# A change to a kernel

A Trainium2 kernel in Tile. Each change is traced through the code before it is run; then its result is given, and at the end why.

## The inputs

From the reference program:

~~~python
D_MODEL = 1024
BATCH = 1
SEQ = 512
DEPTH = 1
FOURIER_GROUPS = 4
FOURIER_WIDTH = D_MODEL // 2
FOURIER_GROUP_DIM = FOURIER_WIDTH // FOURIER_GROUPS
MLA_HEADS = 8
QK_NOPE_DIM = 64
QK_ROPE_DIM = 32
V_HEAD_DIM = (D_MODEL // 2) // MLA_HEADS
Q_LORA_RANK = 384
KV_LORA_RANK = 256
Q_BLOCK = 128
ROPE_THETA = 10000.0
D_FF = 2816
NORM_EPS = 1e-6
N_ADA = 9
W_IN_COLS = FOURIER_WIDTH + Q_LORA_RANK + KV_LORA_RANK + QK_ROPE_DIM + 2 * D_MODEL
SPLIT_1 = FOURIER_WIDTH
SPLIT_2 = SPLIT_1 + Q_LORA_RANK
SPLIT_3 = SPLIT_2 + KV_LORA_RANK
SPLIT_4 = SPLIT_3 + QK_ROPE_DIM
kernel_name = "hybrid_fourier_mla_macaron_adaln_encoder"
_drawn_inputs = setup_inputs
def setup_inputs(seed: int = 0) -> dict:
    key = jax.random.key(seed)
    ks = jax.random.split(key, 24)
    f32 = jnp.float32
    def w(k, shape, fan_in, gain=1.0):
        return (jax.random.normal(k, shape, f32) * (gain * fan_in ** -0.5)).astype(f32)
    def gain(k, shape):
        return 1.0 + 0.02 * jax.random.normal(k, shape, f32)
    L, D = DEPTH, D_MODEL
    x = jax.random.normal(ks[0], (BATCH, SEQ, D), f32)
    c = jax.random.normal(ks[1], (BATCH, D), f32)
    offs = jax.random.randint(ks[2], (BATCH, 1), 0, 1024, dtype=jnp.int32)
    positions = (offs + jnp.arange(SEQ, dtype=jnp.int32)[None, :]).astype(jnp.int32)
    return {
        "x": x,
        "c": c,
        "positions": positions,
        "ada_w": w(ks[3], (L, D, N_ADA * D), D, 0.2),
        "ada_b": 0.02 * jax.random.normal(ks[4], (L, N_ADA * D), f32),
        "ffn1_norm": gain(ks[5], (L, D)),
        "ffn1_w_gate": w(ks[6], (L, D, D_FF), D),
        "ffn1_w_up": w(ks[7], (L, D, D_FF), D),
        "ffn1_w_down": w(ks[8], (L, D_FF, D), D_FF),
        "mix_norm": gain(ks[9], (L, D)),
        "w_in": w(ks[10], (L, D, W_IN_COLS), D),
        "q_norm": gain(ks[11], (L, Q_LORA_RANK)),
        "w_q_up": w(ks[12], (L, Q_LORA_RANK, MLA_HEADS * (QK_NOPE_DIM + QK_ROPE_DIM)), Q_LORA_RANK),
        "kv_norm": gain(ks[13], (L, KV_LORA_RANK)),
        "w_kv_up": w(ks[14], (L, KV_LORA_RANK, MLA_HEADS * (QK_NOPE_DIM + V_HEAD_DIM)), KV_LORA_RANK),
        "w_fourier_out": w(ks[15], (L, FOURIER_WIDTH, D), FOURIER_WIDTH),
        "w_mla_out": w(ks[16], (L, MLA_HEADS * V_HEAD_DIM, D), MLA_HEADS * V_HEAD_DIM),
        "w_out": w(ks[17], (L, D, D), D),
        "ffn2_norm": gain(ks[18], (L, D)),
        "ffn2_w_gate": w(ks[19], (L, D, D_FF), D),
        "ffn2_w_up": w(ks[20], (L, D, D_FF), D),
        "ffn2_w_down": w(ks[21], (L, D_FF, D), D_FF),
        "final_norm": gain(ks[22], (D,)),
    }
def setup_inputs(seed=0):
    import zlib
    import numpy as np
    out = dict(_drawn_inputs(seed))
    spreads = {}
    factors = {'ada_b': 4.585,
     'ffn1_norm': 8.0,
     'mix_norm': 8.0,
     'q_norm': 8.0,
     'w_q_up': 8.0,
     'kv_norm': 8.0,
     'w_kv_up': 5.728,
     'w_mla_out': 5.274,
     'ffn2_norm': 64.0,
     'final_norm': 8.194}
    for name, (base, spread) in spreads.items():
        noise = np.random.default_rng([zlib.crc32(name.encode()), seed]).standard_normal(out[name].shape)
        drawn = base * np.exp(spread * noise) if base else spread * noise
        out[name] = __import__('jax').numpy.asarray(drawn.astype(out[name].dtype))
    for name, factor in factors.items():
        out[name] = (out[name] * factor).astype(out[name].dtype)
    return out
~~~

## The kernel

This version passes the check below. Lines that stand in the diff are not repeated here, as marked.

~~~python
from contextlib import ExitStack
import numpy as np
import concourse.bass as bass
import concourse.tile as tile
from concourse import mybir
from concourse.masks import make_identity
from concourse._compat import with_exitstack
F32 = mybir.dt.float32
F32R = mybir.dt.float32r
I32 = mybir.dt.int32
AF = mybir.ActivationFunctionType
ALU = mybir.AluOpType
AX = mybir.AxisListType
PSUM = bass.MemoryType.PSUM
P = 128
D = 1024
S = 512
HALF = S // 2
DFF = 2816
NF = DFF // P
NC = D // P
NADA = 9
HEADS = 8
NOPE, ROPE, VD = 64, 32, 64
QR, KVR = 384, 256
FW = 512
NG = FW // P
EPS = 1e-6
# ... lines 29 to 34 stand in the diff
    c1 = 6.28125
    c2 = float(np.float32(np.floor((two_pi - c1) * 2.0**20) / 2.0**20))
    c3 = float(np.float32(two_pi - c1 - c2 + 2.4492935982947064e-16))
    d = float(np.remainder(np.longdouble(2.0**13), np.longdouble("6.28318530717958647692528676655900577")))
    e = float(np.remainder(np.longdouble(2.0**22), np.longdouble("6.28318530717958647692528676655900577")))
    d = d - two_pi if d > np.pi else d
    e = e - two_pi if e > np.pi else e
    d1, e1 = np.round(d * 1024) / 1024, np.round(e * 1024) / 1024
    return (c1, c2, c3), (d1, d - d1), (e1, e - e1)
@with_exitstack
def encoder_layer(ctx: ExitStack, tc: tile.TileContext, a: dict):
# ... lines 46 to 59 stand in the diff
    def slot32():
        return flex.tile([P, 2, S], F32, tag="f", name=nm("g"))
    def fetch(src, n):
# ... lines 63 to 77 stand in the diff
        nc.tensor.matmul(out, lhsT=ll, rhs=rh, start=False, stop=last)
# ... lines 79 to 106 stand in the diff
        nc.vector.scalar_tensor_tensor(raw, raw, 1.0, cb, op0=ALU.mult, op1=ALU.mult,
                                       accum_out=mod[:, j:j + 1])
        nc.vector.tensor_add(mod[:, j:j + 1], mod[:, j:j + 1], cols["ada_b"][:, j:j + 1])
    def mod_of(block, c=None):
        return mod[:, block * NC:(block + 1) * NC] if c is None else mod[:, block * NC + c:block * NC + c + 1]
    G = {k: const.tile([P, NC], F32, name="G" + k) for k in ("1", "2", "3")}
    gate = {k: const.tile([P, NC], F32, name="gate" + k) for k in ("1", "3")}
    def make_G(key, norm, sc, c):
        nc.vector.scalar_tensor_tensor(G[key][:, c:c + 1], mod_of(sc, c), 1.0, cols[norm][:, c:c + 1],
# ... lines 116 to 122 stand in the diff
        nc.vector.tensor_scalar(ms[:, :nt], tot[:, :nt], 1.0 / n, EPS, op0=ALU.mult, op1=ALU.add)
        r = tmp.tile([P, 4], F32, tag="r", name=nm("r"))
        nc.gpsimd.tensor_tensor(r[:, :nt], ms[:, :nt], nhalf[:, :nt], op=ALU.pow)
# ... lines 126 to 132 stand in the diff
        def __init__(self, width):
            self.acc = tmp.tile([P, S], F32, tag="ssum", name=nm("ssum"))
            self.width, self.n = width, 0
        def add(self, src):
            w = self.width
            if self.n == 0:
                nc.scalar.activation(self.acc[:, :w], src, AF.Square)
            else:
                sq = tmp.tile([P, S], F32, tag="sq", name=nm("sq"))
# ... lines 142 to 176 stand in the diff
                for m in range(NC):
                    dh, dl = unit(wd[m, :, f0:f0 + nk, :], nk * P)
                    out = pbank()
                    for k in range(nk):
                        ks = slice(k * P, (k + 1) * P)
                        mm3(out, dh[:, ks], dl[:, ks], act[k][:, 0], act[k][:, 1], k == 0, k == nk - 1)
                    nc.vector.scalar_tensor_tensor(xs(m), out, gate[gk][:, m:m + 1], xs(m),
                                                   op0=ALU.mult, op1=ALU.add)
            else:
                units = []
                for m in range(0, NC, 2):
                    raw = wpool.tile([P, SLOT], F32, tag="raw", name=nm("raw"))
                    for j in range(2):
                        nc.sync.dma_start(raw[:, j * nk * P:(j + 1) * nk * P], wd[m + j, :, f0:f0 + nk, :])
                    units.append(split(raw, 2 * nk * P))
                for lo, hi in halves:
                    ssq = SumSq(hi - lo)
                    for m in range(NC):
                        dh, dl = units[m // 2]
                        out = pbank()
                        for k in range(nk):
                            ks = slice(((m % 2) * nk + k) * P, ((m % 2) * nk + k + 1) * P)
                            mm3(out[:, :hi - lo], dh[:, ks], dl[:, ks], act[k][:, 0, lo:hi], act[k][:, 1, lo:hi],
                                k == 0, k == nk - 1)
                        nc.vector.scalar_tensor_tensor(xs(m, lo, hi), out[:, :hi - lo], gate[gk][:, m:m + 1],
                                                       xs(m, lo, hi), op0=ALU.mult, op1=ALU.add)
                        ssq.add(xs(m, lo, hi))
                    after(lo, hi, ssq)
            f0 += nk
# ... lines 206 to 321 stand in the diff
        nc.vector.tensor_add(eo[:, :HALF], t[:, :HALF], t[:, HALF:])
        nc.vector.tensor_sub(eo[:, HALF:], t[:, :HALF], t[:, HALF:])
# ... lines 324 to 339 stand in the diff
                rs = slice(s * HALF + j * P, s * HALF + (j + 1) * P)
                mm3(p[:, j * HALF:(j + 1) * HALF], uf[g][:, 0, rs], uf[g][:, 1, rs], csh[:, :HALF], csl[:, :HALF],
# ... lines 342 to 354 stand in the diff
        pv = po.rearrange("p (s m) -> p s m", s=2)
# ... lines 356 to 443 stand in the diff
        out = pbank()
        for k in range(4):
            ks = slice(k * P, (k + 1) * P)
            mm3(out, wh[:, ks], wl[:, ks], oat[k][:, 0], oat[k][:, 1], k == 0, k == 3)
        t = tmp.tile([P, S], F32, tag="sg", name=nm("yb"))
        nc.vector.tensor_mul(t, out, gb[m // 2][:, m % 2])
        nc.gpsimd.tensor_add(t, t, ya(m))
# ... lines 451 to 457 stand in the diff
        for k in range(4):
            ks = slice(k * P, (k + 1) * P)
            mm3(out, wh[:, ks], wl[:, ks], ym[k][:, 0], ym[k][:, 1], k == 0, k == 3)
        nc.vector.scalar_tensor_tensor(xs(m), out, mod_of(G2, m), xs(m), op0=ALU.mult, op1=ALU.add)
    units = []
    for m in range(0, NC, 2):
        raw = wpool.tile([P, SLOT], F32, tag="raw", name=nm("raw"))
        for j in range(2):
            nc.sync.dma_start(raw[:, j * 4 * P:(j + 1) * 4 * P], a["wout"][m + j, :, 4:8, :])
        units.append(split(raw, SLOT))
    h3 = [slot() for _ in range(NC)]
    for lo, hi in halves:
        ssq = SumSq(hi - lo)
        for m in range(NC):
            wh, wl = units[m // 2]
            out = pbank()
            for k in range(4):
                ks = slice(((m % 2) * 4 + k) * P, ((m % 2) * 4 + k + 1) * P)
                mm3(out[:, :hi - lo], wh[:, ks], wl[:, ks], ym[4 + k][:, 0, lo:hi], ym[4 + k][:, 1, lo:hi],
                    k == 0, k == 3)
# ... lines 478 to 485 stand in the diff
        for m in range(NC):
            t = tmp.tile([P, S], F32, tag="t", name=nm("fin"))
# ... lines 488 to 494 stand in the diff
    return np.ascontiguousarray(w.reshape(k // P, P, m // P, P).transpose(2, 1, 0, 3))
def _chunks(v):
    return np.ascontiguousarray(v.reshape(-1, P).T)
def _constants():
    f32 = np.float32
    row = np.arange(P) % 64
    i = (np.arange(P) % 16).astype(f32)
    freq = (f32(1) / np.power(10000.0, (i * f32(2) / f32(ROPE)).astype(np.float64)).astype(f32)).astype(f32)
    phase = np.where(row < 32, f32(np.pi / 2), f32(0)).astype(f32)
    sgn = np.where((row >= 32) & (row < 48), f32(-1), f32(1)).astype(f32)
    smat = (np.arange(64)[:, None] % 32 == np.arange(P)[None, :] % 32).astype(f32)
    n = np.arange(P)
    ang = 2 * np.pi * ((n[:, None] * n[None, :]) % P) / P
    cs = np.concatenate([np.cos(ang), np.sin(ang)], axis=1).astype(f32)
    td = np.zeros((2, P, 4, HALF))
    for s in range(2):
        for j in range(2):
            t = j * P + np.arange(P)[:, None]
            k = 2 * np.arange(HALF)[None, :] + s
            ang = 2 * np.pi * ((t * k) % S) / S
            td[s, :, 2 * j] = np.cos(ang) / 256
            td[s, :, 2 * j + 1] = -np.sin(ang) / 256
    return freq, phase, sgn, smat, cs, td.reshape(2, P, 4 * HALF).astype(f32)
def kernel(**inputs):
    import concourse.bacc as bacc
    from concourse.bass_utils import run_bass_kernel_spmd
    v = {k: np.asarray(t) for k, t in inputs.items()}
    freq, phase, sgn, smat, cs, td = _constants()
    s1, s2, s3, s4 = FW, FW + QR, FW + QR + KVR, FW + QR + KVR + ROPE
    rot = np.arange(s3, s4)
    swap = np.concatenate([rot[16:], rot[:16]])
    rope = np.concatenate([rot, swap])
    win_cols = np.concatenate([rope, rope, np.arange(s2, s3), np.arange(s1, s2), np.arange(0, s1),
                               np.arange(s4, s4 + 2 * D)])
    q_cols, k_cols, v_cols = [], [], []
    for h in range(HEADS):
        q0, k0 = h * (NOPE + ROPE), h * (NOPE + VD)
        nope = np.arange(q0, q0 + NOPE)
        r = np.arange(q0 + NOPE, q0 + NOPE + ROPE)
        r = np.concatenate([r, r[16:], r[:16]])
        q_cols += [nope, r] if h % 2 == 0 else [r, nope]
        k_cols.append(np.arange(k0, k0 + NOPE))
        v_cols.append(np.arange(k0 + NOPE, k0 + NOPE + VD))
    q_cols, k_cols, v_cols = map(np.concatenate, (q_cols, k_cols, v_cols))
    small = np.concatenate([
        _chunks(v["ada_b"][0]), _chunks(v["ffn1_norm"][0]), _chunks(v["mix_norm"][0]), _chunks(v["ffn2_norm"][0]),
        _chunks(v["final_norm"]), _chunks(v["q_norm"][0]), _chunks(v["kv_norm"][0]),
        freq[:, None], phase[:, None], sgn[:, None]], axis=1)
    arrays = {
        "small": small,
        "c": v["c"],
        "positions": v["positions"],
        "xT": v["x"][0].T,
# ... lines 548 to 553 stand in the diff
        "wv": v["w_kv_up"][0][:, v_cols].reshape(2, P, HEADS * VD).transpose(1, 0, 2),
        "wfo": _units(v["w_fourier_out"][0]),
        "wmo": _units(v["w_mla_out"][0]),
        "wout": _units(v["w_out"][0]),
        "smat": smat, "cs": cs, "td": td,
    }
    arrays = {f"in_{k}": np.ascontiguousarray(t) for k, t in arrays.items()}
    nc = bacc.Bacc("TRN2", target_bir_lowering=False, num_devices=1)
    args = {}
    for k, t in arrays.items():
        args[k[3:]] = nc.dram_tensor(k, t.shape, mybir.dt.from_np(t.dtype), kind="ExternalInput").ap()
    args["out"] = nc.dram_tensor("out_y", (D, S), F32, kind="ExternalOutput").ap()
    args["xd"] = nc.dram_tensor("x_kept", (NC // 2, P, 2, S), F32, kind="Internal").ap()
    with tile.TileContext(nc) as tc:
        encoder_layer(tc, args)
    r = run_bass_kernel_spmd(nc, [arrays], core_ids=[0])
    return np.ascontiguousarray(np.asarray(r.results[0]["out_y"]).T)[None]
~~~

## The check

Each version is built for the chip and then run in the instruction-level simulator with its race detector on. The run must end, and the outputs must be finite and agree with the reference within bounds. A version can fail by a data race, a semaphore race, a deadlock, NaN or inf, wrong values, a read of memory that it has not written, or a refusal by the build. The simulator fills memory that was never written with NaN and refuses most reads of bytes that still belong to an earlier tile. Tile gives a tile its slot at its first write; tiles of one tag take their slots in the order in which the code first writes them, while other ready work may be reordered; a deadlock over slots is found when the kernel is built. The race detector takes semaphore waits and drains, with what follows from them, as order. Queue order serves between TensorE's matmuls and transposes, except in the row-tile case below; on another engine it does not order a compute instruction's write after an earlier compute instruction's read, whatever the distance. It also counts as data races, when nothing orders them, two engines on one PSUM bank and 32-partition quadrant, reads included; two matmuls from different row tiles of one tiling mode into one bank and quadrant; and two Pool instructions in which different Q7 cores both read or both write the same 16 partitions, the cores being counted from each operand's start partition. A wait on an engine's compute instruction covers its earlier compute instructions. Most reads of SBUF or PSUM bytes last written under another tensor's name are refused, padding included.

## Change 1, to the kernel above

~~~diff
--- before.py
+++ after.py
@@ -29,6 +29,8 @@
 SM_SCALE = float((NOPE + ROPE) ** -0.5)
 PARTS = (6, 6, 6, 4)
 SLOT = 1024
+NSLOT = 31
+LEAD = 3
 SH1, SC1, G1, SH2, SC2, G2, SH3, SC3, G3 = range(9)
 def _two_pi_parts():
     two_pi = 6.283185307179586476925286766559
@@ -46,14 +48,14 @@
     nc = tc.nc
     const = ctx.enter_context(tc.tile_pool(name="const", bufs=1))
     wpool = ctx.enter_context(tc.tile_pool(name="wpool", bufs=4))
-    flex = ctx.enter_context(tc.tile_pool(name="flex", bufs=28))
+    flex = ctx.enter_context(tc.tile_pool(name="flex", bufs=NSLOT))
     tmp = ctx.enter_context(tc.tile_pool(name="tmp", bufs=2))
     ps = ctx.enter_context(tc.tile_pool(name="ps", bufs=4, space=PSUM))
     count = [0]
     def nm(base):
         count[0] += 1
         return f"{base}_{count[0]}"
-    def pbank(tag="mm", bufs=4):
+    def pbank(tag="mm", bufs=6):
         return ps.tile([P, S], F32, tag=tag, name=nm("ps_" + tag), bufs=bufs)
     def slot():
         return flex.tile([P, 2, S], F32R, tag="f", name=nm("f"))
@@ -63,15 +65,14 @@
         raw = wpool.tile([P, SLOT], F32, tag="raw", name=nm("raw"))
         nc.sync.dma_start(raw[:, :n], src)
         return raw
-    def split(raw, n, hi=None, lo=None):
-        if hi is None:
-            hi = wpool.tile([P, SLOT], F32R, tag="hi", name=nm("hi"), bufs=5)
-            lo = wpool.tile([P, SLOT], F32R, tag="lo", name=nm("lo"), bufs=5)
+    def split(raw, n, engine=nc.vector):
+        hi = wpool.tile([P, SLOT], F32R, tag="hi", name=nm("hi"), bufs=5)
+        lo = wpool.tile([P, SLOT], F32R, tag="lo", name=nm("lo"), bufs=5)
         nc.scalar.copy(hi[:, :n], raw[:, :n])
-        nc.vector.tensor_sub(lo[:, :n], raw[:, :n], hi[:, :n].bitcast(F32))
+        engine.tensor_sub(lo[:, :n], raw[:, :n], hi[:, :n].bitcast(F32))
         return hi, lo
-    def unit(src, n):
-        return split(fetch(src, n), n)
+    def unit(src, n, engine=nc.vector):
+        return split(fetch(src, n), n, engine)
     def mm3(out, lh, ll, rh, rl, first, last):
         nc.tensor.matmul(out, lhsT=lh, rhs=rh, start=first, stop=False)
         nc.tensor.matmul(out, lhsT=lh, rhs=rl, start=False, stop=False)
@@ -79,28 +80,32 @@
     def split_to(hi, lo, src):
         nc.scalar.copy(hi, src)
         nc.vector.tensor_sub(lo, src, hi.bitcast(F32))
+    x = [slot32() for _ in range(NC // 2)]
+    def xs(c, lo=0, hi=S):
+        return x[c // 2][:, c % 2, lo:hi]
+    for i in range(NC // 2):
+        nc.sync.dma_start(x[i], a["xT"][2 * i * P:2 * (i + 1) * P, :].rearrange("(c p) t -> p c t", p=P))
     small = const.tile([P, a["small"].shape[1]], F32, name="small")
-    nc.sync.dma_start(small, a["small"])
+    nc.gpsimd.dma_start(small, a["small"])
     o = 0
     cols = {}
     for name, n in (("ada_b", 72), ("n1", 8), ("nm", 8), ("n2", 8), ("nf", 8), ("qn", 3), ("kvn", 2),
                     ("freq", 1), ("phase", 1), ("sgn", 1)):
         cols[name] = small[:, o:o + n]
         o += n
-    cb = const.tile([P, D], F32, name="cb")
+    cb = slot32().rearrange("p c t -> p (c t)")
     nc.sync.dma_start(cb, a["c"].broadcast_to([P, D]))
-    nc.scalar.activation(cb, cb, AF.Silu)
-    x = [slot32() for _ in range(NC // 2)]
-    def xs(c, lo=0, hi=S):
-        return x[c // 2][:, c % 2, lo:hi]
-    for i in range(NC // 2):
-        nc.sync.dma_start(x[i], a["xT"][2 * i * P:2 * (i + 1) * P, :].rearrange("(c p) t -> p c t", p=P))
+    smat = const.tile([64, P], F32, name="smat")
+    nc.gpsimd.dma_start(smat, a["smat"])
+    with_pos = tmp.tile([P, S], I32, tag="sg", name="pos_i")
+    nc.gpsimd.dma_start(with_pos, a["positions"].broadcast_to([P, S]))
     ident = const.tile([P, P], F32, name="ident")
     make_identity(nc, ident)
     ones = const.tile([P, P], F32, name="ones")
     nc.gpsimd.memset(ones, 1.0)
     nhalf = const.tile([P, 4], F32, name="nhalf")
     nc.gpsimd.memset(nhalf, -0.5)
+    nc.scalar.activation(cb, cb, AF.Silu)
     mod = const.tile([P, 72], F32, name="mod")
     def ada(j):
         raw = fetch(a["ada_w"][j], D)
@@ -116,7 +121,7 @@
                                        op0=ALU.add, op1=ALU.mult)
     def inv_rms(sq, n, width):
         nt = width // P
-        tot = pbank("aux", 1)
+        tot = pbank("aux", 2)
         for t in range(nt):
             nc.tensor.matmul(tot[:, t:t + 1], lhsT=sq[:, t * P:(t + 1) * P], rhs=ones[:, 0:1], start=True, stop=True)
         ms = tmp.tile([P, 4], F32, tag="ms", name=nm("ms"))
@@ -126,7 +131,7 @@
         dg = tmp.tile([P, S], F32, tag="dg", name=nm("dg"), bufs=1)
         for t in range(nt):
             nc.vector.tensor_scalar_mul(dg[:, t * P:(t + 1) * P], ident, r[:, t:t + 1])
-        R = pbank("aux2", 1)
+        R = pbank("aux", 2)
         nc.tensor.matmul(R[:, :width], lhsT=ones, rhs=dg[:, :width], start=True, stop=True)
         return R[:, :width]
     class SumSq:
@@ -142,35 +147,53 @@
                 nc.scalar.activation(sq[:, :w], src, AF.Square)
                 nc.vector.tensor_add(self.acc[:, :w], self.acc[:, :w], sq[:, :w])
             self.n += 1
+    def make_hc(h, c, lo, hi, R, key, sh):
+        w = hi - lo
+        t = tmp.tile([P, S], F32, tag="t", name=nm("t"))
+        nc.vector.scalar_tensor_tensor(t[:, :w], xs(c, lo, hi), G[key][:, c:c + 1], R, op0=ALU.mult, op1=ALU.mult)
+        nc.scalar.activation(h[c][:, 0, lo:hi], t[:, :w], AF.Identity, bias=mod_of(sh, c))
+        nc.vector.scalar_tensor_tensor(h[c][:, 1, lo:hi], t[:, :w], mod_of(sh, c), h[c][:, 0, lo:hi].bitcast(F32),
+                                       op0=ALU.add, op1=ALU.subtract)
     def make_h(h, lo, hi, ssq, key, sh):
         R = inv_rms(ssq.acc, D, hi - lo)
-        w = hi - lo
         for c in range(NC):
-            t = tmp.tile([P, S], F32, tag="t", name=nm("t"))
-            nc.vector.tensor_mul(t[:, :w], xs(c, lo, hi), R)
-            nc.scalar.activation(t[:, :w], t[:, :w], AF.Identity, bias=mod_of(sh, c), scale=G[key][:, c:c + 1])
-            split_to(h[c][:, 0, lo:hi], h[c][:, 1, lo:hi], t[:, :w])
+            make_hc(h, c, lo, hi, R, key, sh)
     halves = ((0, HALF), (HALF, S))
-    def ffn(h, wg, wu, wd, gk, background, after):
+    def ffn(h, wg, wu, wd, gk, lead, background, after):
+        def hidden(pg, pu):
+            sg = tmp.tile([P, S], F32, tag="sg", name=nm("sg"))
+            nc.scalar.activation(sg, pg, AF.Silu)
+            nc.vector.tensor_mul(sg, pu, sg)
+            s = slot()
+            split_to(s[:, 0], s[:, 1], sg)
+            return s
+        def products(f, w, out, lo, hi):
+            for c in range(NC):
+                cs = slice(c * P, (c + 1) * P)
+                mm3(out[:, lo:hi], w[0][:, cs], w[1][:, cs], h[c][:, 0, lo:hi], h[c][:, 1, lo:hi],
+                    c == 0, c == NC - 1)
         f0 = 0
         for pi, nk in enumerate(PARTS):
             act = []
-            for f in range(f0, f0 + nk):
-                gh, gl = unit(wg[f], D)
-                uh, ul = unit(wu[f], D)
+            f = f0
+            if pi == 0 and lead is not None:
+                act += [hidden(*p) for p in lead()]
+                f += LEAD
+            elif pi == 0:
+                w = [unit(t[i], D) for i in range(2) for t in (wg, wu)]
+                out = [pbank() for _ in w]
+                for lo, hi in halves:
+                    for i in range(4):
+                        products(f + i // 2, w[i], out[i], lo, hi)
+                for i in range(2):
+                    act.append(hidden(*out[2 * i:2 * i + 2]))
+                f += 2
+            for f in range(f, f0 + nk):
+                g, u = unit(wg[f], D), unit(wu[f], D)
                 pg, pu = pbank(), pbank()
-                for lo, hi in (halves if f == 0 else ((0, S),)):
-                    for w_h, w_l, out in ((gh, gl, pg), (uh, ul, pu)):
-                        for c in range(NC):
-                            cs = slice(c * P, (c + 1) * P)
-                            mm3(out[:, lo:hi], w_h[:, cs], w_l[:, cs], h[c][:, 0, lo:hi], h[c][:, 1, lo:hi],
-                                c == 0, c == NC - 1)
-                sg = tmp.tile([P, S], F32, tag="sg", name=nm("sg"))
-                nc.scalar.activation(sg, pg, AF.Silu)
-                nc.vector.tensor_mul(sg, pu, sg)
-                s = slot()
-                split_to(s[:, 0], s[:, 1], sg)
-                act.append(s)
+                products(f, g, pg, 0, S)
+                products(f, u, pu, 0, S)
+                act.append(hidden(pg, pu))
                 background()
             last = pi == len(PARTS) - 1
             if not last:
@@ -206,116 +229,133 @@
     ssq = SumSq(S)
     for c in range(NC):
         ssq.add(xs(c))
-    for c in range(NC):
-        ada(SC1 * NC + c)
-        ada(SH1 * NC + c)
-        make_G("1", "n1", SC1, c)
     h1 = [slot() for _ in range(NC)]
-    make_h(h1, 0, S, ssq, "1", SH1)
-    todo = [G1 * NC + c for c in range(NC)] + [b * NC + c for c in range(NC) for b in (SC2, SH2)] + \
-        [b * NC + c for b in (G2, SC3, SH3, G3) for c in range(NC)]
-    done = [0]
-    def background(n=2):
-        for _ in range(n):
-            if done[0] == len(todo):
-                return
-            j = todo[done[0]]
-            ada(j)
-            done[0] += 1
-            b, c = divmod(j, NC)
+    R1 = inv_rms(ssq.acc, D, S)
+    def lead():
+        out = [pbank() for _ in range(2 * LEAD)]
+        for c in range(NC):
+            ada(SC1 * NC + c)
+            ada(SH1 * NC + c)
+            raw = fetch(a["lead"][c], 2 * LEAD * P)
+            make_G("1", "n1", SC1, c)
+            make_hc(h1, c, 0, S, R1, "1", SH1)
+            wh, wl = split(raw, 2 * LEAD * P, engine=nc.gpsimd)
+            for i in range(2 * LEAD):
+                ms = slice(i * P, (i + 1) * P)
+                mm3(out[i], wh[:, ms], wl[:, ms], h1[c][:, 0], h1[c][:, 1], c == 0, c == NC - 1)
+        return [out[2 * i:2 * i + 2] for i in range(LEAD)]
+    half_pair = slot32()
+    tq = [half_pair[:, 0], half_pair[:, 1]]
+    table = const.tile([P, S], F32, name="table")
+    def rope_tables():
+        (c1, c2, c3), (d1, d2), (e1, e2) = _two_pi_parts()
+        M0, M13, M22 = 1.5 * 2.0**23, 1.5 * 2.0**36, 1.5 * 2.0**45
+        V = nc.vector
+        ang, s1, s2 = slot32(), slot32(), slot32()
+        A, B, C, E, F, H = ang[:, 0], ang[:, 1], s1[:, 0], s1[:, 1], s2[:, 0], s2[:, 1]
+        V.tensor_copy(A, with_pos)
+        V.tensor_scalar_mul(A, A, cols["freq"])
+        V.tensor_scalar(B, A, M13, M13, op0=ALU.add, op1=ALU.subtract)
+        yield
+        V.tensor_sub(A, A, B)
+        V.tensor_scalar(C, B, M22, M22, op0=ALU.add, op1=ALU.subtract)
+        V.tensor_sub(B, B, C)
+        yield
+        V.tensor_scalar_mul(E, B, d2 * 2.0**-13)
+        V.scalar_tensor_tensor(F, B, d1 * 2.0**-13, A, op0=ALU.mult, op1=ALU.add)
+        V.scalar_tensor_tensor(A, C, e1 * 2.0**-22, F, op0=ALU.mult, op1=ALU.add)
+        yield
+        V.scalar_tensor_tensor(B, C, e2 * 2.0**-22, E, op0=ALU.mult, op1=ALU.add)
+        V.tensor_scalar(C, A, float(1.0 / (2 * np.pi)), M0, op0=ALU.mult, op1=ALU.add)
+        V.tensor_scalar(E, C, M0, None, op0=ALU.subtract)
+        yield
+        V.scalar_tensor_tensor(F, E, -c1, A, op0=ALU.mult, op1=ALU.add)
+        V.scalar_tensor_tensor(A, E, -c2, F, op0=ALU.mult, op1=ALU.add)
+        V.scalar_tensor_tensor(F, E, -c3, A, op0=ALU.mult, op1=ALU.add)
+        yield
+        V.tensor_add(A, F, B)
+        V.tensor_scalar(C, A, cols["phase"], None, op0=ALU.add)
+        V.tensor_scalar(E, C, float(np.pi), float(-2 * np.pi), op0=ALU.is_gt, op1=ALU.mult)
+        yield
+        V.tensor_add(F, C, E)
+        V.tensor_scalar(H, F, 3.1415925, -3.1415925, op0=ALU.min, op1=ALU.max)
+        nc.scalar.activation(table, H, AF.Sin, scale=cols["sgn"])
+        yield
+        nc.gpsimd.memset(tq[0][0:64], SM_SCALE)
+        nc.gpsimd.memset(tq[1][64:128], SM_SCALE)
+        V.tensor_scalar_mul(tq[0][64:128], table[64:128], SM_SCALE)
+        V.tensor_scalar_mul(tq[1][0:64], table[0:64], SM_SCALE)
+        yield
+    def later_ada():
+        for b, c in [(G1, c) for c in range(NC)] + [(b, c) for c in range(NC) for b in (SC2, SH2)] + \
+                [(b, c) for b in (G2, SC3, SH3, G3) for c in range(NC)]:
+            ada(b * NC + c)
             if b in (SC2, SC3):
                 make_G("2" if b == SC2 else "3", "nm" if b == SC2 else "n2", b, c)
             if b in (G1, G3):
                 k = "1" if b == G1 else "3"
                 nc.vector.tensor_scalar_mul(gate[k][:, c:c + 1], mod_of(b, c), 0.5)
+            yield
+    ada_steps, rope_steps = later_ada(), rope_tables()
+    calls = [0]
+    def background():
+        calls[0] += 1
+        next(ada_steps, None)
+        next(ada_steps, None)
+        if calls[0] >= 6:
+            next(rope_steps, None)
     h2 = [slot() for _ in range(NC)]
-    ffn(h1, a["wg1"], a["wu1"], a["wd1"], "1", background,
+    ffn(h1, a["wg1"], a["wu1"], a["wd1"], "1", lead, background,
         lambda lo, hi, ssq: make_h(h2, lo, hi, ssq, "2", SH2))
     xd = a["xd"]
     for i in range(NC // 2):
-        nc.sync.dma_start(xd[i], x[i])
-    table = const.tile([P, S], F32, name="table")
-    tq = [const.tile([P, S], F32, name=f"tq{i}") for i in range(2)]
-    with_pos = tmp.tile([P, S], I32, tag="sg", name="pos_i")
-    nc.gpsimd.dma_start(with_pos, a["positions"].broadcast_to([P, S]))
-    ang = slot32()
-    s1, s2 = slot32(), slot32()
-    (c1, c2, c3), (d1, d2), (e1, e2) = _two_pi_parts()
-    M0, M13, M22 = 1.5 * 2.0**23, 1.5 * 2.0**36, 1.5 * 2.0**45
-    V = nc.vector
-    A, B = ang[:, 0], ang[:, 1]
-    C, E = s1[:, 0], s1[:, 1]
-    F, H = s2[:, 0], s2[:, 1]
-    V.tensor_copy(A, with_pos)
-    V.tensor_scalar_mul(A, A, cols["freq"])
-    V.tensor_scalar(B, A, M13, M13, op0=ALU.add, op1=ALU.subtract)
-    V.tensor_sub(A, A, B)
-    V.tensor_scalar(C, B, M22, M22, op0=ALU.add, op1=ALU.subtract)
-    V.tensor_sub(B, B, C)
-    V.tensor_scalar_mul(E, B, d2 * 2.0**-13)
-    V.scalar_tensor_tensor(F, B, d1 * 2.0**-13, A, op0=ALU.mult, op1=ALU.add)
-    V.scalar_tensor_tensor(A, C, e1 * 2.0**-22, F, op0=ALU.mult, op1=ALU.add)
-    V.scalar_tensor_tensor(B, C, e2 * 2.0**-22, E, op0=ALU.mult, op1=ALU.add)
-    V.tensor_scalar(C, A, float(1.0 / (2 * np.pi)), M0, op0=ALU.mult, op1=ALU.add)
-    V.tensor_scalar(E, C, M0, None, op0=ALU.subtract)
-    V.scalar_tensor_tensor(F, E, -c1, A, op0=ALU.mult, op1=ALU.add)
-    V.scalar_tensor_tensor(A, E, -c2, F, op0=ALU.mult, op1=ALU.add)
-    V.scalar_tensor_tensor(F, E, -c3, A, op0=ALU.mult, op1=ALU.add)
-    V.tensor_add(A, F, B)
-    V.tensor_scalar(C, A, cols["phase"], None, op0=ALU.add)
-    V.tensor_scalar(E, C, float(np.pi), float(-2 * np.pi), op0=ALU.is_gt, op1=ALU.mult)
-    V.tensor_add(F, C, E)
-    V.tensor_scalar(H, F, 3.1415925, -3.1415925, op0=ALU.min, op1=ALU.max)
-    nc.scalar.activation(table, H, AF.Sin, scale=cols["sgn"])
-    V.tensor_scalar_mul(tq[0][64:128], table[64:128], SM_SCALE)
-    V.tensor_scalar_mul(tq[1][0:64], table[0:64], SM_SCALE)
-    nc.gpsimd.memset(tq[0][0:64], SM_SCALE)
-    nc.gpsimd.memset(tq[1][64:128], SM_SCALE)
-    smat = const.tile([64, P], F32, name="smat")
-    nc.sync.dma_start(smat, a["smat"])
-    chunk_i = [0]
-    def in_chunk(first=False):
-        wh, wl = unit(a["win"][chunk_i[0]], D)
-        chunk_i[0] += 1
-        out = pbank()
-        for lo, hi in (halves if first else ((0, S),)):
-            for c in range(NC):
-                cs = slice(c * P, (c + 1) * P)
-                mm3(out[:, lo:hi], wh[:, cs], wl[:, cs], h2[c][:, 0, lo:hi], h2[c][:, 1, lo:hi], c == 0, c == NC - 1)
+        nc.gpsimd.dma_start(xd[i], x[i])
+    def in_weights(i):
+        return unit(a["win"][i], D)
+    def in_products(w, out, lo, hi):
+        for c in range(NC):
+            cs = slice(c * P, (c + 1) * P)
+            mm3(out[:, lo:hi], w[0][:, cs], w[1][:, cs], h2[c][:, 0, lo:hi], h2[c][:, 1, lo:hi], c == 0, c == NC - 1)
+    def in_chunk(i):
+        w, out = in_weights(i), pbank()
+        in_products(w, out, 0, S)
         return out
-    KH = [const.tile([P, S], F32R, name=f"KH{i}") for i in range(2)]
-    KL = [const.tile([P, S], F32R, name=f"KL{i}") for i in range(2)]
-    pk = in_chunk(True)
+    I_KV, I_Q, I_U, I_GA, I_GB = 1, 3, 6, 10, 18
+    w4 = [in_weights(i) for i in range(4)]
+    o4 = [pbank() for _ in w4]
+    for lo, hi in halves:
+        for w, out in zip(w4, o4):
+            in_products(w, out, lo, hi)
+    K = [slot() for _ in range(2)]
     kt = tmp.tile([P, S], F32, tag="sg", name="kt")
-    nc.vector.tensor_mul(kt[0:64], pk[0:64], table[0:64])
-    pkr = pbank()
-    nc.tensor.matmul(pkr, lhsT=smat, rhs=kt[0:64], start=True, stop=True)
-    split_to(KH[0][64:128], KL[0][64:128], pkr[64:128])
-    split_to(KH[1][0:64], KL[1][0:64], pkr[0:64])
-    def latent(n, rank, norm):
-        raw = []
-        sq = SumSq(S)
-        for i in range(n):
-            p = in_chunk()
-            t = slot32()
-            nc.scalar.copy(t[:, 0], p)
-            sq.add(t[:, 0])
-            raw.append(t)
+    nc.vector.tensor_mul(kt[0:64], o4[0][0:64], table[0:64])
+    lat = []
+    kv_sq, q_sq = SumSq(S), SumSq(S)
+    def keep(p, sq):
+        t = slot32()
+        nc.scalar.copy(t[:, 0], p)
+        sq.add(t[:, 0])
+        lat.append(t)
+    keep(o4[1], kv_sq)
+    keep(o4[2], kv_sq)
+    keep(o4[3], q_sq)
+    keep(in_chunk(I_Q + 1), q_sq)
+    def latent(ts, sq, rank, norm):
         R = inv_rms(sq.acc, rank, S)
-        out = []
-        for i in range(n):
-            t = raw[i]
+        for i, t in enumerate(ts):
             nc.vector.scalar_tensor_tensor(t[:, 1], t[:, 0], cols[norm][:, i:i + 1], R, op0=ALU.mult, op1=ALU.mult)
             s = slot()
             split_to(s[:, 0], s[:, 1], t[:, 1])
-            out.append(s)
-        return out
-    kvl = latent(KVR // P, KVR, "kvn")
-    ql = latent(QR // P, QR, "qn")
-    background(4)
+            yield s
+    pkr = pbank()
+    nc.tensor.matmul(pkr, lhsT=smat, rhs=kt[0:64], start=True, stop=True)
+    split_to(K[0][64:128, 0], K[0][64:128, 1], pkr[64:128])
+    split_to(K[1][0:64, 0], K[1][0:64, 1], pkr[0:64])
+    kvl = list(latent(lat[:2], kv_sq, KVR, "kvn"))
+    keep(in_chunk(I_Q + 2), q_sq)
     uf = []
-    for g in range(NG):
-        p = in_chunk()
+    def fourier_in(g):
+        p = in_chunk(I_U + g)
         t = tmp.tile([P, S], F32, tag="sg", name=nm("u"))
         nc.scalar.copy(t, p)
         eo = tmp.tile([P, S], F32, tag="sg", name=nm("eo"))
@@ -324,16 +364,24 @@
         s = slot()
         split_to(s[:, 0], s[:, 1], eo)
         uf.append(s)
-        background(2)
+        next(ada_steps, None)
+    fourier_in(0)
+    ql = list(latent(lat[2:], q_sq, QR, "qn"))
+    for g in range(1, NG):
+        fourier_in(g)
+    ga = [slot32() for _ in range(NC // 2)]
+    gb = [slot32() for _ in range(NC // 2)]
+    def gate_chunk(m):
+        p = in_chunk(I_GA + m)
+        nc.scalar.activation((ga if m < NC else gb)[m % NC // 2][:, m % 2], p, AF.Sigmoid)
+        next(ada_steps, None)
+    gate_chunk(0)
     csh, csl = unit(a["cs"], 2 * P)
-    tdh, tdl = [], []
-    for s in range(2):
-        hi_, lo_ = unit(a["td"][s], SLOT)
-        tdh.append(hi_)
-        tdl.append(lo_)
+    td = [unit(a["td"][s], SLOT) for s in range(2)]
     yf = []
     for g in range(NG):
         po = pbank()
+        abs_ = []
         for s in range(2):
             p = pbank()
             for j in range(2):
@@ -342,13 +390,16 @@
                     True, True)
             ab = slot()
             split_to(ab[:, 0], ab[:, 1], p)
+            abs_.append(ab)
+        gate_chunk(1 + g)
+        for s in range(2):
             n = 0
             for j in range(2):
                 for part in range(2):
                     rs = slice(j * HALF + part * P, j * HALF + (part + 1) * P)
                     ts_ = slice(n * HALF, (n + 1) * HALF)
-                    mm3(po[:, s * HALF:(s + 1) * HALF], ab[:, 0, rs], ab[:, 1, rs], tdh[s][:, ts_], tdl[s][:, ts_],
-                        n == 0, n == 3)
+                    mm3(po[:, s * HALF:(s + 1) * HALF], abs_[s][:, 0, rs], abs_[s][:, 1, rs],
+                        td[s][0][:, ts_], td[s][1][:, ts_], n == 0, n == 3)
                     n += 1
         y = slot()
         yv = y.rearrange("p h (m s) -> p h s m", s=2)
@@ -356,88 +407,115 @@
         nc.scalar.copy(yv[:, 0], pv)
         nc.vector.tensor_sub(yv[:, 1], pv, yv[:, 0].bitcast(F32))
         yf.append(y)
-    yacc = [slot32() for _ in range(NC // 2)]
-    def ya(c):
-        return yacc[c // 2][:, c % 2]
-    for m in range(NC):
+    for m in range(1 + NG, 2 * NC):
+        gate_chunk(m)
+    for _ in ada_steps:
+        pass
+    vw = unit(a["wv"], 2 * S)
+    v = []
+    for hv in range(2):
+        v.append([slot() for _ in range(2)])
+        for j2 in range(2):
+            p = pbank()
+            for j in range(2):
+                js = slice((2 * j2 + j) * P, (2 * j2 + j + 1) * P)
+                for k in range(2):
+                    ks = slice(k * S + hv * HALF, k * S + (hv + 1) * HALF)
+                    mm3(p[:, j * HALF:(j + 1) * HALF], kvl[k][:, 0, js], kvl[k][:, 1, js], vw[0][:, ks], vw[1][:, ks],
+                        k == 0, k == 1)
+            split_to(v[hv][j2][:, 0], v[hv][j2][:, 1], p)
+    def values(pair, j):
+        t = v[pair // 2][j // 2]
+        cs = slice((j % 2) * HALF + (pair % 2) * P, (j % 2) * HALF + (pair % 2 + 1) * P)
+        return t[:, 0, cs], t[:, 1, cs]
+    def queries(hd):
+        par, pair = hd % 2, hd // 2
+        if par == 0:
+            w = unit(a["wk"][pair], 2 * P, nc.gpsimd)
+            p = pbank()
+            for k in range(2):
+                ks = slice(k * P, (k + 1) * P)
+                mm3(p, w[0][:, ks], w[1][:, ks], kvl[k][:, 0], kvl[k][:, 1], k == 0, k == 1)
+            split_to(K[0][0:64, 0], K[0][0:64, 1], p[0:64])
+            split_to(K[1][64:128, 0], K[1][64:128, 1], p[64:128])
+        w = unit(a["wq"][hd], 3 * P, nc.gpsimd)
+        p = pbank()
+        for k in range(3):
+            ks = slice(k * P, (k + 1) * P)
+            mm3(p, w[0][:, ks], w[1][:, ks], ql[k][:, 0], ql[k][:, 1], k == 0, k == 2)
+        qt = tmp.tile([P, S], F32, tag="sg", name=nm("qt"))
+        nc.vector.tensor_mul(qt, p, tq[par])
+        q = slot()
+        split_to(q[:, 0], q[:, 1], qt)
+        return q
+    def weights(hd, q):
+        kh, kl = K[hd % 2][:, 0], K[hd % 2][:, 1]
+        st = tmp.tile([P, 12], F32, tag="st", name=nm("st"), bufs=3)
+        pr = [slot32() for _ in range(2)]
+        pr = [pr[c // 2][:, c % 2] for c in range(4)]
+        for c in range(4):
+            js = slice(c * P, (c + 1) * P)
+            sc = pbank()
+            mm3(sc, q[:, 0, js], q[:, 1, js], kh, kl, True, True)
+            nc.vector.tensor_reduce(st[:, c:c + 1], sc, axis=AX.X, op=ALU.max, negate=True)
+            nc.scalar.activation(pr[c], sc, AF.Exp, bias=st[:, c:c + 1], accum_out=st[:, 4 + c:5 + c])
+        nc.vector.reciprocal(st[:, 8:12], st[:, 4:8])
+        for c in range(4):
+            nc.gpsimd.tensor_scalar(pr[c], pr[c], st[:, 8 + c:9 + c], 1.0, op0=ALU.mult, op1=ALU.mult)
+        return pr
+    oat = []
+    def attend(hd, pr):
+        par, pair = hd % 2, hd // 2
+        if par == 0:
+            oat.append(slot())
+        po = pbank()
+        pts = []
+        def turned(j):
+            pp = pbank("aux", 2)
+            for c in range(4):
+                nc.tensor.transpose(pp[:, c * P:(c + 1) * P], pr[c][:, j * P:(j + 1) * P], ident)
+            s = slot()
+            split_to(s[:, 0], s[:, 1], pp)
+            pts.append(s)
+        def product(j):
+            vh, vl = values(pair, j)
+            mm3(po, vh, vl, pts[j][:, 0], pts[j][:, 1], j == 0, j == 3)
+        turned(0)
+        for j in range(1, 4):
+            turned(j)
+            product(j - 1)
+        product(3)
+        rows = slice(par * 64, par * 64 + 64)
+        split_to(oat[pair][rows, 0], oat[pair][rows, 1], po[rows])
+    def fourier_out(m):
         wh, wl = unit(a["wfo"][m], NG * P)
         out = pbank()
         for k in range(NG):
             ks = slice(k * P, (k + 1) * P)
             mm3(out, wh[:, ks], wl[:, ks], yf[k][:, 0], yf[k][:, 1], k == 0, k == NG - 1)
-        nc.scalar.copy(ya(m), out)
-    for m in range(NC):
-        p = in_chunk()
-        t = tmp.tile([P, S], F32, tag="sg", name=nm("ga"))
-        nc.scalar.activation(t, p, AF.Sigmoid)
-        nc.vector.tensor_mul(ya(m), ya(m), t)
-        background(2)
-    gb = [slot32() for _ in range(NC // 2)]
-    for m in range(NC):
-        p = in_chunk()
-        nc.scalar.activation(gb[m // 2][:, m % 2], p, AF.Sigmoid)
-        background(2)
-    vh, vl = [], []
-    vw = unit(a["wv"], 2 * S)
-    for j in range(4):
-        js = slice(j * P, (j + 1) * P)
-        p = pbank()
-        for k in range(2):
-            ks = slice(k * S, (k + 1) * S)
-            mm3(p, kvl[k][:, 0, js], kvl[k][:, 1, js], vw[0][:, ks], vw[1][:, ks], k == 0, k == 1)
-        s = slot()
-        split_to(s[:, 0], s[:, 1], p)
-        vh.append(s[:, 0])
-        vl.append(s[:, 1])
-    oat = []
+        nc.vector.tensor_mul(ga[m // 2][:, m % 2], out, ga[m // 2][:, m % 2])
+    def ya(m):
+        return ga[m // 2][:, m % 2]
+    for m in range(4):
+        fourier_out(m)
+    q_next = queries(0)
+    fourier_out(4)
+    fourier_out(5)
+    p_next = weights(0, q_next)
+    q_next = queries(1)
+    fourier_out(6)
+    fourier_out(7)
     for hd in range(HEADS):
-        par, pair = hd % 2, hd // 2
-        wq = unit(a["wq"][hd], 3 * P)
-        p = pbank()
-        for k in range(3):
-            ks = slice(k * P, (k + 1) * P)
-            mm3(p, wq[0][:, ks], wq[1][:, ks], ql[k][:, 0], ql[k][:, 1], k == 0, k == 2)
-        qt = tmp.tile([P, S], F32, tag="sg", name=nm("qt"))
-        nc.vector.tensor_mul(qt, p, tq[par])
-        q = slot()
-        split_to(q[:, 0], q[:, 1], qt)
-        if par == 0:
-            wk = unit(a["wk"][pair], 2 * P)
-            p = pbank()
-            for k in range(2):
-                ks = slice(k * P, (k + 1) * P)
-                mm3(p, wk[0][:, ks], wk[1][:, ks], kvl[k][:, 0], kvl[k][:, 1], k == 0, k == 1)
-            split_to(KH[0][0:64], KL[0][0:64], p[0:64])
-            split_to(KH[1][64:128], KL[1][64:128], p[64:128])
-            oat.append(slot())
-        pt = []
-        for c in range(4):
-            js = slice(c * P, (c + 1) * P)
-            sc = pbank("mm")
-            mm3(sc, q[:, 0, js], q[:, 1, js], KH[par], KL[par], True, True)
-            st = tmp.tile([P, 4], F32, tag="st", name=nm("st"), bufs=8)
-            nc.vector.reduce_max(st[:, 0:1], sc, axis=AX.X)
-            nc.vector.tensor_scalar_mul(st[:, 1:2], st[:, 0:1], -1.0)
-            pr = flex.tile([P, S], F32, tag="f", name=nm("p"))
-            nc.scalar.activation(pr, sc, AF.Exp, bias=st[:, 1:2], accum_out=st[:, 2:3])
-            nc.vector.reciprocal(st[:, 3:4], st[:, 2:3])
-            nc.gpsimd.tensor_scalar(pr, pr, st[:, 3:4], 1.0, op0=ALU.mult, op1=ALU.mult)
-            pt.append(pr)
-        po = pbank()
-        for j in range(4):
-            pp = pbank("pt", 2)
-            for c in range(4):
-                nc.tensor.transpose(pp[:, c * P:(c + 1) * P], pt[c][:, j * P:(j + 1) * P], ident)
-            s = slot()
-            split_to(s[:, 0], s[:, 1], pp)
-            vs = slice(pair * P, (pair + 1) * P)
-            mm3(po, vh[j][:, vs], vl[j][:, vs], s[:, 0], s[:, 1], j == 0, j == 3)
-        rows = slice(par * 64, par * 64 + 64)
-        split_to(oat[pair][rows, 0], oat[pair][rows, 1], po[rows])
+        p_now = p_next
+        if hd + 1 < HEADS:
+            p_next = weights(hd + 1, q_next)
+        if hd + 2 < HEADS:
+            q_next = queries(hd + 2)
+        attend(hd, p_now)
     x2 = [slot32() for _ in range(NC // 2)]
     x[:] = x2
     for i in range(NC // 2):
-        nc.sync.dma_start(x[i], xd[i])
+        nc.gpsimd.dma_start(x[i], xd[i])
     ym = []
     for m in range(NC):
         wh, wl = unit(a["wmo"][m], 4 * P)
@@ -451,7 +529,6 @@
         s = slot()
         split_to(s[:, 0], s[:, 1], t)
         ym.append(s)
-        background(2)
     for m in range(NC):
         wh, wl = unit(a["wout"][m, :, 0:4, :], 4 * P)
         out = pbank()
@@ -478,8 +555,6 @@
             nc.vector.scalar_tensor_tensor(xs(m, lo, hi), out[:, :hi - lo], mod_of(G2, m), xs(m, lo, hi),
                                            op0=ALU.mult, op1=ALU.add)
             ssq.add(xs(m, lo, hi))
-        if lo == 0:
-            background(64)
         make_h(h3, lo, hi, ssq, "3", SH3)
     def final(lo, hi, ssq):
         R = inv_rms(ssq.acc, D, hi - lo)
@@ -488,7 +563,7 @@
             nc.vector.scalar_tensor_tensor(t[:, :hi - lo], xs(m, lo, hi), cols["nf"][:, m:m + 1], R,
                                            op0=ALU.mult, op1=ALU.mult)
             nc.sync.dma_start(a["out"][m * P:(m + 1) * P, lo:hi], t[:, :hi - lo])
-    ffn(h3, a["wg2"], a["wu2"], a["wd2"], "3", lambda: None, final)
+    ffn(h3, a["wg2"], a["wu2"], a["wd2"], "3", None, lambda: None, final)
 def _units(w, cols=None):
     w = w if cols is None else w[:, cols]
     k, m = w.shape
@@ -548,6 +623,8 @@
         "ada_w": v["ada_w"][0].T.reshape(NADA * NC, P, D),
         "wg1": _units(v["ffn1_w_gate"][0]), "wu1": _units(v["ffn1_w_up"][0]), "wd1": _units(v["ffn1_w_down"][0]),
         "wg2": _units(v["ffn2_w_gate"][0]), "wu2": _units(v["ffn2_w_up"][0]), "wd2": _units(v["ffn2_w_down"][0]),
+        "lead": np.concatenate([v[f"ffn1_w_{k}"][0][:, f * P:(f + 1) * P] for f in range(LEAD) for k in ("gate", "up")],
+                               axis=1).reshape(NC, P, 2 * LEAD * P),
         "win": _units(v["w_in"][0], win_cols),
         "wq": _units(v["w_q_up"][0], q_cols),
         "wk": _units(v["w_kv_up"][0], k_cols),
~~~

### Trace

1. The diff, in order.
 - Constants: `NSLOT = 31`, `LEAD = 3`; flex goes from 28 to 31 slots; tag "mm" from 4 to 6 banks; "aux2" and "pt" fold into "aux" with 2.
 - `split`/`unit` take an engine.
 - `x` loads first; `cb` moves to a flex slot; `small`, `smat`, `with_pos` load on the gpsimd queue, `with_pos` early under tag "sg".
 - `make_hc` replaces the body of `make_h`.
 - `ffn` gains `lead`, `hidden`, `products`.
 - `later_ada` and `rope_tables` become generators that `background` steps; `tq` becomes `half_pair` in flex.
 - `win` chunks are indexed and reordered; K moves to flex; gates come before `fourier_out`.
 - Attention is pipelined as `queries`, `weights`, `attend`.
 - The later `background` calls go; a host array `lead` is added.

2. Space. Flex grows by 3 × 4096 = 12288 bytes per partition. Const loses `cb` 4096, KH/KL 8192 and `tq` 4096, which is 16384. The sum falls by about 4 KiB. PSUM is 6 + 2 = 8 banks, the same eight as 4 + 1 + 1 + 2. It fits.

3. Start-up. `cb` is written by its DMA and then by the Silu before `ada` reads it. `with_pos` holds one of two "sg" slots until rope step one; could it block `hidden`? Slots come from a free pool, so successive `sg` tiles reuse the other slot, each being released after its `split_to`. No cycle.

4. `make_hc`. t = x·G·R takes one PSUM input (R), which is within the VectorE limit of one. The high part is rounded t + shift, and the low part is (t + shift) − high. The algebra equals the old form. `mod_of(sh, c)` and `G["1"]` for column c are written by the two `ada` calls and `make_G` just above.

5. `lead`. Six banks hold out[0..5], all of tag "mm". R1 stays in an "aux" bank, and nothing else asks for "aux" in that loop. Array rows c·128..+127 and 768 columns match `fetch(a["lead"][c], 768)`, with order gate, up for f = 0, 1, 2; `out[2 * i:2 * i + 2]` pairs them. GpSimd subtracts SBUF operands only, which is legal there.

6. `ffn` part 0 of the first layer, by hand. `PARTS[0]` is 6, f0 = 0. `act += [hidden(*p) for p in lead()]` makes three entries, and `f += LEAD` sets f = 3. The loop `for f in range(f, f0 + nk)` runs f = 3, 4, 5 and calls `background()` three times, not six.

7. What do those three calls produce? Each runs `next(ada_steps, None)` twice, so six steps run. `later_ada` begins with `[(G1, c) for c in range(NC)]`, and each step ends by writing `gate["1"][:, c:c + 1]` and yielding. After six steps columns 0 to 5 are written; columns 6 and 7 are not. Does `lead` step the generator? Its body calls `ada(SC1 * NC + c)` and `ada(SH1 * NC + c)` only. `calls[0] >= 6` touches only the rope.

8. Who reads them next? Part 0 is not the last, so the branch under `if not last:` runs `for m in range(NC)` with `gate[gk][:, m:m + 1]` as the scalar of `scalar_tensor_tensor(xs(m), out, gate[gk][:, m:m + 1], xs(m), ...)`. At m = 6 and m = 7 it reads `gate["1"][:, 6:7]` and `[:, 7:8]`. That loop contains no `background()` call. The earlier kernel made six calls of two steps, 12 in all, so all eight columns preceded the loop.

9. Could reordering rescue it? The write of columns 6 and 7 is traced at call 4, in part 1 (f = 6). In program order the read comes first, so the tracked dependency is a write after a read, and the write is held behind the read. `gate` is a const tile with its own slot, and no other statement fills those columns. The read meets bytes never written, on every schedule.

10. Could a build failure come before that? Flex lifetimes, counted in slots:
 - First FFN: x 4, cb 1, h1 8, two parts' acts 12, rope 3, half_pair 1: 29.
 - Fourier, g = 0, after its `gate_chunk`: h2 8, half_pair, cb, K 2, kvl 2, ql 3, uf 4, ga 1, two `ab`, then y: 25. Later trips add gates and y but release uf.
 - After the gates: about 29, and h2 then frees eight before v needs four.
 - Attention, hd = 4: half_pair 1, K 2, kvl 2, ql 3, ga and gb 8, v 4, oat 3, two pr pairs 4, q 1: 28. `pts` need at most three at a time, since `product(j - 1)` releases each. That makes 31 of 31.
 - hd = 5 would reach 32 with four pts, but kvl, ql and half_pair (6) are free after `queries(7)`.
 No slot cycle appears.

11. Weight slots. hi/lo have 5 each. `w4` holds four; cs and the two td hold three while `gate_chunk` takes one; the end-of-FFN `units` hold four. These fit. The widest bank use is `lead` with six of six, released by `hidden` before the next `pbank`.

12. Remaining places. The rope takes eight steps, on calls 6 to 13 of 19 (3 + 6 + 6 + 4), so `table` and `tq` precede their readers. Ada steps reach 38 by the end of the FFN, past the 24 needed for `h2`; the rest drain by `for _ in ada_steps`, before the second FFN. There `lead` is None, and `G3` is complete. `nc.vector.tensor_reduce(..., negate=True)` has its definition outside the printed lines; the Trainium skill does not say, and nothing printed contradicts it.

13. Weighing. One certain fault: `gate["1"]` columns 6 and 7 are read by the part 0 down projection before any write. The bytes are NaN-filled, so a NaN in x would also follow, but the offending event met first is the read of unwritten memory. The forecast is G, with E the neighbouring label for the same fault.

Verdict before the run: it reads memory that it has not written, or goes out of bounds (chance of passing: 3 in 100).

### Result

The version read memory that it had not written, or went out of bounds.

~~~text
RuntimeError: Attempt to read data for sbuf tensor gate1_100 (id: 21) accessed memory that's uninitialized
~~~

## Trying a fix

Steps 6 to 9 found it. The message's `gate1_100` (id: 21) is likely `gate["1"]`, whose columns 6 and 7 lack their two steps of `later_ada`. Part 0's three `background()` calls must take eight steps; taking three each supplies nine.

~~~diff
--- before.py
+++ after.py
@@ -301,4 +301,6 @@
     def background():
         calls[0] += 1
+        if calls[0] <= PARTS[0] - LEAD:
+            next(ada_steps, None)
         next(ada_steps, None)
         next(ada_steps, None)
~~~

Calls 1 to 3 now take nine steps, so all eight columns of `gate["1"]` are written before part 0's down projection reads them. The ninth step, for `SC2` column 0, writes only `mod` and `G["2"]`. No tile is added; the extra steps share tag "raw" and release it at once. The remaining risk is a fault that the early stop hid, such as `negate=True`; a flex slot cycle at 31 of 31 in attention would already have stopped the build. Chance of passing: 83 in 100.

The patched version passed the check.

The code names that tile with `name="gate" + k`, so the message's `gate1` is `gate["1"]`. The run confirms that the early steps were enough; it was not run on a chip. The patch cures the fault, adds no order beyond that of the writes before their reads, and gives up no part of the change. By the count, two steps of `ada_steps` in all inside `lead` would also make eight; that was not run. In the forecast, "writes only `mod` and `G["2"]`" leaves out `raw`, which `ada` overwrites, and "31 of 31 in attention" repeats step 10's miscount, which is corrected below.

## Why change 1 failed

The deciding rule is the one stated for the check, a refused read of unwritten memory; the counts come from the code. Tile keeps program order between conflicting accesses to the tile, so a write of these columns traced after the read cannot supply it.

The result on a chip would be wrong too (not run): stale SBUF bytes would scale the update of `xs(6)` and `xs(7)`, and the later write does not redo it.

The trace in hindsight. Steps 6 to 9 decided it.

Step 10 is false in "v 4" at hd = 4. `values` takes `v[pair // 2]`, and pair is 2 there, so only `v[1]`, two slots, is still needed. `kvl` too is last read before `attend(4)`, in `queries(6)`, so the base is then 24, not "28", and with three pts 27, not "31 of 31". The "32" for hd = 5 rests on the same base. The fuller trip is hd = 3, where v is still 4 and oat is 2: a base of 27, and at most 30 with three pts, still below 31.

Step 1 is false in saying that the `win` chunks are "reordered": both versions take them in the order 0 to 25, and only the work around them moves. Nothing rested on it.

In step 12, the 18 ada steps left after the FFN are covered by the 20 calls of `next(ada_steps, None)` in `fourier_in` and `gate_chunk`, so the loop `for _ in ada_steps` finds none to take. Nothing rested on it.

Step 12 left `negate=True` open; the patched version keeps that call, so the build and simulator accept it.

To carry over. When a change moves loop trips elsewhere and work is stepped on each trip, recount the steps completed before each reader, and compare them with the steps needed to write all that the reader takes.
